# A change to a kernel

A Trainium2 kernel in raw Bass. Each change is traced through the code before it is run; then its result is given, and at the end why.

## The inputs

From the reference program:

~~~python
D_MODEL = 1024
BATCH = 1
SEQ = 512
DEPTH = 1
CHUNK = 64
POOL_WIDTH = 1024
POOL_WINDOWS = (2, 4, 8, 16)
POOL_GROUPS = len(POOL_WINDOWS)
POOL_GROUP_WIDTH = POOL_WIDTH // POOL_GROUPS
HGRN_WIDTH = 1024
HGRN_EXPAND = 128
HGRN_HEADS = HGRN_WIDTH // HGRN_EXPAND
HGRN_HEAD_V = HGRN_WIDTH // HGRN_HEADS
MIX_WIDTH = POOL_WIDTH + HGRN_WIDTH
IN_WIDTH = 2 * POOL_WIDTH + 4 * HGRN_WIDTH
EPS = 1e-6
N_BRANCH = 4
BRANCH_WIDTH = 512
Q_BLOCK = 128
GM_GROUPS = 4
GM_CHUNK = 128
GM_GROUP_DIM = BRANCH_WIDTH // GM_GROUPS
DSA_HEADS = 4
DSA_HEAD_DIM = BRANCH_WIDTH // DSA_HEADS
DSA_LATENT = 128
IDX_HEADS = 4
IDX_DIM = 64
TOPK_MAX = 256
CONV_WIDTH = 3
FOX_HEADS = 4
FOX_HEAD_DIM = BRANCH_WIDTH // FOX_HEADS
W = BRANCH_WIDTH
IN_SPLITS = (
    W, W, W,
    W, DSA_LATENT, IDX_HEADS * IDX_DIM, IDX_DIM, IDX_HEADS, W,
    W, W, W, W,
    W, W, W, FOX_HEADS, W,
    N_BRANCH * D_MODEL,
)
IN_WIDTH_2 = sum(IN_SPLITS)
_drawn_inputs = setup_inputs
def setup_inputs(seed=0):
    out = dict(first_inputs(seed))
    for name, value in second_inputs(seed + 1).items():
        if name != "x":
            out[name + "_2"] = value
    return out
def setup_inputs(seed=0):
    import zlib
    import numpy as np
    out = dict(_drawn_inputs(seed))
    spreads = {}
    factors = {'ada_b': 4.162,
     'pool_scale': 5.148,
     'hgrn_norm_w': 4.024,
     'norm_post_w': 3.37,
     'gm_ln_g_2': 21.889,
     'gm_ln_b_2': 51.127,
     'gm_b_s_2': 10.353,
     'dsa_kv_g_2': 8.0,
     'fox_b_f_2': 29.96}
    for name, (base, spread) in spreads.items():
        noise = np.random.default_rng([zlib.crc32(name.encode()), seed]).standard_normal(out[name].shape)
        drawn = base * np.exp(spread * noise) if base else spread * noise
        out[name] = __import__('jax').numpy.asarray(drawn.astype(out[name].dtype))
    for name, factor in factors.items():
        out[name] = (out[name] * factor).astype(out[name].dtype)
    return out
~~~

## The kernel

This version passes the check below. Parts that the changes do not touch are left out, as marked.

~~~python
import numpy as np
import concourse.bass as bass
from concourse import mybir
from contextlib import ExitStack
P = 128
S = 512
TT = S // P
D = 1024
KT = D // P
HEADS = 8
C = 64
NC = S // C
EPS = 1e-6
U = 1024
RING = 5
# ... lines 16 to 24 left out
ORDER = [u for u in FETCH if u[0] == "fk"]
# ... lines 26 to 32 left out
for kind in ("bs", "bq", "av", "au", "az"):
# ... lines 34 to 36 left out
for kind in ("dq", "dk", "dv", "bz", "dz"):
# ... lines 38 to 40 left out
ORDER += [("w2", j) for j in range(8)]
ADA = ("ada", "gate_ada")
FETCH += ORDER[KT:]
UNIT = {u: n for n, u in enumerate(ORDER)}
USED = [u for u in ORDER if u[0] not in ADA]
STEP = {u: k for k, u in enumerate(USED)}
ADA_RING = 8
# ... lines 48 to 50 left out
WIDTH = {"fk": 7 * P, "pw": 512, "bs": 2 * SIDE}
TOKEN_UNITS = {"i": 4, "wo": 8, "bs": 4, "av": 4, "dv": 4, "w2": 4}
# ... lines 53 to 60 left out
BY_DVE = ("gp", "gh", "pw", "az", "bz", "cz", "dz", "cx", "cb", "br", "w2")
GATE_ORDER = [u for u in USED if u[0] in GATES]
RESULT = {}
FREED = []
_freed = {"act": 0, "dve": 0}
for _kind, _j in USED:
    _per = TOKEN_UNITS.get(_kind, 1)
    if _j % _per:
        continue
    RESULT[_kind, _j // _per] = len(FREED)
    if _kind == "fk" and _j:
        continue
# ... lines 73 to 82 left out
HALVES = [0, 1, 2, 4, 8, 16, 32, 64]
NL = len(HALVES)
_first = STEP["q", 4]
LEVEL_AT = {USED[_first + n]: m for m, n in enumerate([*range(0, 16, 2), 20, 22, 24, 26, 28, 29, 30, 31])}
WIDEN_AT = {USED[STEP[u] + 1]: m for u, m in LEVEL_AT.items()}
assert len(LEVEL_AT) == len(WIDEN_AT) == 2 * NL and STEP["q", 7] < _first + 20 and USED[_first + 33] == ("gh", 0)
B = 32
NS = NL - 2
LEVEL_BANKS = {}
# ... lines 92 to 99 left out
HEAD_AT = {u: n for n, u in enumerate([("gh", j) for j in range(8)] + [("wo", 0), ("wo", 1)])}
# ... lines 101 to 113 left out
TOPK_STEPS = [3, 3, 3, 0, 2, 2, 1, 1, 1, 1, 1, 1] + 15 * [2]
# ... lines 115 to 119 left out
TOGETHER = {("wo", 15): 4, ("bs", 2): 3, ("w2", 7): 2}
# ... lines 121 to 123 left out
def topk_rounds(slot):
    if slot not in range(len(TOPK_STEPS)):
        return []
    first = sum(TOPK_STEPS[:slot])
    return [(1 + i // ROUNDS, i % ROUNDS) for i in range(first, min(first + TOPK_STEPS[slot], 3 * ROUNDS))]
# ... lines 129 to 133 left out
for _name, _n in (("c", 8), ("ada_b", 16), ("pre_w", 8), ("pool_scale", 8), ("lb", 8), ("nw", 1),
                  ("conv_w", 12)):
    PAR[_name] = slice(_at, _at + _n)
    _at += _n
NPAR = _at
def program(nc, dram, out):
    f32, f32r, bf16, i32 = mybir.dt.float32, mybir.dt.float32r, mybir.dt.bfloat16, mybir.dt.int32
    ALU, ACT, AX = mybir.AluOpType, mybir.ActivationFunctionType, mybir.AxisListType
    with ExitStack() as ctx:
# ... lines 143 to 162 left out
        gate_post = at("gate_post", R_GP, [P, D])
# ... lines 164 to 178 left out
        def cols(n):
# ... lines 180 to 182 left out
        ss_h, rstd_h, ss_kv, rstd_kv, ss_o, rstd_o = (cols(n) for n in (4, 4, 4, 4, 8, 8))
        top_max, top_neg, row_sum, row_inv = cols(32), cols(32), cols(32), cols(32)
        bn, bn_mean, rstd_v, cum_q, idx_w, top8, bf_col, pick_f, forget_tok = (
            cols(n) for n in (24, 8, 4, 16, 16, 8, 1, 8, 16))
        x_in = at("x_in", R_V, [P, TT, D])
        ada_raw = [at("ada_raw0", R_K, [P, ADA_RING // 2, U]), at("ada_raw1", R_B, [P, ADA_RING // 2, U])]
        turn_x = at("turn_x", R_H, [P, TT, P])
        squares = at("squares", R_G, [P, D])
# ... lines 191 to 194 left out
        junk = at("junk", R_X, [P, D])
# ... lines 196 to 204 left out
        values = at("values", R_V, [P, TT, D])
# ... lines 206 to 224 left out
        x_again = at("x_again", R_V, [P, TT, D])
        x2_at = at("x2", R_B, [P, TT, D])
        x2 = [x2_at[:, t, :] for t in range(TT)]
        gate_row = at("gate_row", R_HT + 16384, [P, D])
        post_row = at("post_row", R_HT + 20480, [P, D])
        kv_row = at("kv_row", R_H + 8192, [P, P])
        norm_row = at("norm_row", R_H, [P, D])
        x2_normed = at("x2_normed", R_K, [P, TT, D])
        left_squares, y_squares = at("left_squares", R_X, [P, TT, S]), at("y_squares", R_X + 4096, [P, S])
        first_hi, first_lo = at("first_hi", R_G, [P, U], f32r), at("first_lo", R_G + 4096, [P, U], f32r)
        x2_squares = at("x2_squares", R_H + 4096, [P, D])
# ... lines 236 to 274 left out
        final_row = at("final_row", R_K, [P, D])
        assert M + 33024 <= nc.sbuf_usable_end, (M, nc.sbuf_usable_end)
        acc = [ctx.enter_context(nc.psum_tensor(f"acc{n}", [P, S], f32)) for n in range(4)]
        side = [ctx.enter_context(nc.psum_tensor(f"side{n}", [P, S], f32)) for n in range(4)]
        def sem(name):
            return ctx.enter_context(nc.semaphore(name))
# ... lines 281 to 287 left out
        unit_used = sem("unit_used")
        freed = {"act": sem("freed_act"), "dve": sem("freed_dve")}
# ... lines 290 to 313 left out
        left_squared = sem("left_squared")
        tiles_made, f_heads_made = sem("tiles_made"), sem("f_heads_made")
        x2_rstd, x2_norm_made, x2T_made, h2_hi_made, h2_made = (
            sem(n) for n in ("x2_rstd", "x2_norm_made", "x2T_made", "h2_hi_made", "h2_made"))
        small_rows, up_here, spatial_here, masked = sem("small_rows"), sem("up_here"), sem("spatial_here"), sem("masked")
        lat_rstd, lat_made, idxT_made, idxT_copied = sem("lat_rstd"), sem("lat_made"), sem("idxT_made"), sem("idxT_copied")
        dots_made, relu_made, cut_made = sem("dots_made"), sem("relu_made"), sem("cut_made")
        relu_used, sel_made = sem("relu_used"), sem("sel_made")
        latq_made, latq_copied = sem("latq_made"), sem("latq_copied")
        logits_made, max_made, exp_made, probs_made = sem("logits_made"), sem("max_made"), sem("exp_made"), sem("probs_made")
        turned, bank2_read, summed, bank3_read = (
            sem(n) for n in ("turned", "bank2_read", "summed", "bank3_read"))
        bn_made, bn_rstd, v_made, mixed_made, mixed_read = (
            sem(n) for n in ("bn_made", "bn_rstd", "v_made", "mixed_made", "mixed_read"))
        y_final, y_hi_made, y_made = sem("y_final"), sem("y_hi_made"), sem("y_made")
        fgt_made, fgt_abs, fgt_ln, fgt_sum, fgt_hi, fgt_ready = (
# ... lines 330 to 335 stand in the diff
            by, n = FREED[result]
            eng.wait_ge(freed[by], n)
        def wait_read(eng, use):
            copies, n = banks_read(use)
            eng.wait_ge(level_copied if copies == "level" else outer_copied, n)
        def wait_tile(eng, end, t):
            if t < TT - 1:
                eng.wait_ge(tiles_made, (TT - 1) * GROUP_ENDS.index(end) + t + 1)
            else:
                eng.wait_ge(unit_used, STEP[end] + 1)
        def split_at(k):
            if USED[k] == ("bs", 0):
                return first_hi[:, :], first_lo[:, :]
            return w_hi[:, k % SPLITS, :], w_lo[:, k % SPLITS, :]
        def ada_tile(j):
            return ada_raw[j % ADA_RING // 4][:, j % 4, :]
        def gate_e(n):
            return silu_e[:, :] if n < 16 else silu_e2[:, :]
        def level_view(tile, half):
            return tile.rearrange("p (n w) -> p n w", w=2 * half)
        block = ctx.enter_context(nc.Block())
        @block.sync
        def _(sp):
            for kind, j in FETCH:
                if kind == "x":
                    sp.dma_start(x_in[:, j, :], dram["x"][j * P:(j + 1) * P, :]).then_inc(x_here[j], 16)
                    continue
                if kind == "ada":
                    last = j - ADA_RING
                    if last >= 0:
                        sp.wait_ge(ada_summed, ada_count("ada", last))
                        if last == 3:
                            sp.wait_ge(mod_summed, 2)
                    sp.dma_start(ada_tile(j), dram["ada"][j, :, :]).then_inc(ada_in[j % ADA_RING], 16)
                    continue
                n = UNIT[kind, j]
                if n >= RING:
                    last = ORDER[n - RING]
                    if last[0] == "gate_ada":
                        sp.wait_ge(ada_summed, ada_count(*last))
                    else:
                        sp.wait_ge(lo_made, STEP[last] + 1)
                if kind == "gate_ada":
                    src = dram["ada_w"][j * P:(j + 1) * P, 2 * D:3 * D]
                else:
                    src = dram[kind][j if kind != "wo" else j // 8 * 8 + wo_pair(j), :, :]
                width = WIDTH.get(kind, U)
                sp.dma_start(raw[:, n % RING, 0:width], src).then_inc(raw_in[n % RING], 16)
            out_tiles = out.rearrange("(t p) d -> p t d", p=P)
            for t in range(TT):
                sp.wait_ge(left_made, t + 1)
                sp.wait_ge(out_made, t + 1)
                sp.dma_start(out_tiles[:, t, :], x2[t]).then_inc(stored, 16)
            sp.wait_ge(stored, 16 * TT)
        @block.gpsimd
        def _(pool):
# ... lines 392 to 417 left out
            def window_sums(g):
# ... lines 419 to 422 left out
                for r in range(g + 1):
                    dst, shift = sums[r % 2], 1 << r
                    reach += shift
                    ins = nc.gpsimd.tensor_tensor(out=dst[:, :, reach:], in0=src[:, :, reach:],
                                                  in1=src[:, :, reach - shift:16 + S - shift], op=ALU.add)
# ... lines 428 to 439 left out
            pool.wait_ge(unit_used, STEP["gh", 7] + 1)
# ... lines 441 to 447 left out
            for o, name in enumerate(("w_uk", "w_uv")):
# ... lines 449 to 462 left out
            pool.wait_ge(unit_used, STEP["br", 2 * KT - 1] + 1)
            pool.dma_start(final_row[:, :], dram["final_g"].partition_broadcast(P)).then_inc(final_here, 16)
        @block.scalar
        def _(act):
# ... lines 467 to 471 left out
            def split_hi(k):
                kind, j = USED[k]
                n, width = UNIT[kind, j], WIDTH.get(kind, U)
                act.wait_ge(raw_in[n % RING], 16 * (n // RING + 1))
                if k >= SPLITS and (kind, j) != ("bs", 0):
                    act.wait_ge(unit_used, k - SPLITS + 1)
                nc.scalar.activation(split_at(k)[0][:, 0:width], raw[:, n % RING, 0:width], ACT.Copy)\
# ... lines 479 to 486 left out
            def rstd_of_x(t):
                then(nc.scalar.activation(rstd[:, t:t + 1], ss[:, t:t + 1], ACT.Ln, scale=1.0 / D, bias=EPS))
# ... lines 489 to 498 left out
            def copy_xT(kt):
                act.wait_ge(xT_made, kt) if kt < 7 else act.wait_ge(x7_made, 1)
                nc.scalar.activation(hT_full[:, kt, :], (acc + side)[kt][:, :], ACT.Copy).then_inc(xT_copied, 1)
# ... lines 502 to 518 left out
            def copy_out(dst, result, by, **more):
                nc.scalar.activation(dst, acc[result % 4][:, :], ACT.Copy, **more).then_inc(by, 1)
            def enter_second_block():
                def square_y(t):
                    wait_tile(act, ("wo", 15), t)
                    nc.scalar.activation(y_squares[:, :], acc[(RESULT["wo", 1] + t) % 4][:, :], ACT.Square,
                                         accum_out=ss_y[:, 4 + t:5 + t]).then_inc(y_squared, 1)
                def rstd_of_y(t):
                    act.wait_ge(y_squared, t + 1)
                    then(nc.scalar.activation(rstd_y[:, t:t + 1], ss_y[:, 4 + t:5 + t], ACT.Ln, scale=1.0 / D,
                                              bias=ss_y[:, 8 + t:9 + t]))
                    nc.scalar.activation(rstd_y[:, t:t + 1], rstd_y[:, t:t + 1], ACT.Exp, scale=-0.5).then_inc(y_rstd, 1)
                def rstd_of_x2(t):
                    act.wait_ge(x2_made, t + 1)
                    then(nc.scalar.activation(x2_squares[:, :], x2[t], ACT.Square, accum_out=ss_h[:, t:t + 1]))
                    then(nc.scalar.activation(rstd_h[:, t:t + 1], ss_h[:, t:t + 1], ACT.Ln, scale=1.0 / D, bias=EPS))
                    nc.scalar.activation(rstd_h[:, t:t + 1], rstd_h[:, t:t + 1], ACT.Exp, scale=-0.5).then_inc(x2_rstd, 1)
                def upper_h2(t):
                    for n in (2 * t, 2 * t + 1):
                        act.wait_ge(x2T_made, n + 1)
                        half = n % 2
                        nc.scalar.activation(hT_hi[:, 4 * half:4 * half + 4, t * P:(t + 1) * P],
# ... lines 541 to 562 left out
            def side_slot(slot):
# ... lines 564 to 569 left out
                for s in SUM_AT.get(slot, []):
                    if s % 4 == 3:
# ... lines 572 to 577 left out
                        else:
                            tok = slice((q % TT) * P, (q % TT + 1) * P)
                            nc.scalar.activation(y_raw["d"][:, :, tok], side[3][:, :].rearrange("p (h s) -> p h s", s=P),
# ... lines 581 to 623 left out
            def copy_outer(m):
                act.wait_ge(scores_made, m + 1)
                pair, l = m // NL, m % NL
                if l == NS:
                    ps = side[LEVEL_BANKS[m][0] % 4]
                    for b in (0, 2):
                        ins = nc.scalar.activation(blocks(attn[pair], b, b + 1),
                                                   ps[b * B:(b + 1) * B, :].rearrange("p (n s) -> p n s", s=B), ACT.Copy)
# ... lines 632 to 640 left out
            for k, (kind, j) in enumerate(USED):
# ... lines 642 to 653 left out
                if g is not None:
                    act.wait_ge(d_made, g + 1)
                    if g:
                        act.wait_ge(unit_used, STEP["pw", g - 1] + 1)
# ... lines 658 to 672 left out
                if (kind, j) not in EARLIER and (kind, j) not in GROUP_ENDS and k >= KT:
                    act.wait_ge(unit_used, k + 1)
                if (kind, j) == ("fk", KT - 1):
                    for h in range(HEADS - 1):
                        if h < HEADS - 2:
                            act.wait_ge(f_heads_made, h + 1)
                        else:
                            act.wait_ge(unit_used, k + 1)
                        nc.scalar.activation(forget_g[:, h, :], (acc + side)[h][:, :], ACT.Exp, scale=-1.0)\
                            .then_inc(freed["act"] if h < 4 else side_f_read, 1)
                if kind == "f":
                    nc.scalar.activation(forget_g[:, j, :], acc[RESULT[kind, j] % 4][:, :], ACT.Exp, scale=-1.0)\
                        .then_inc(freed["act"], 1)
                if kind == "q":
                    nc.scalar.activation(queries[:, j, :], acc[RESULT[kind, j] % 4][:, :], ACT.Copy)\
                        .then_inc(freed["act"], 1)
                if kind == "u":
                    if j >= 2:
                        act.wait_ge(d_lo_made, j // 2)
                    nc.scalar.activation(u_pad[:, j % 2, 16:], acc[RESULT[kind, j] % 4][:, :], ACT.Copy)\
                        .then_inc(freed["act"], 1)
# ... lines 694 to 701 left out
                if (kind, j % 4) == ("i", 3):
                    act.wait_ge(d_lo_made, 4)
                    for t in range(TT):
                        r = RESULT["i", j // 4] + t
                        wait_tile(act, (kind, j), t)
                        nc.scalar.activation(values[:, t, (j // 4) * S:(j // 4 + 1) * S], acc[r % 4][:, :], ACT.Copy)\
                            .then_inc(freed["act"], 1)
# ... lines 709 to 714 left out
                if (kind, j) == ("wo", 7):
                    for t in range(TT):
                        r = RESULT["wo", 0] + t
                        wait_tile(act, (kind, j), t)
                        nc.scalar.activation(y_left[:, t, :], acc[r % 4][:, :], ACT.Copy).then_inc(freed["act"], 1)
# ... lines 720 to 726 left out
                if (kind, j) == ("bs", 3):
                    for t in range(TT):
                        wait_tile(act, (kind, j), t)
                        nc.scalar.activation(side_tok[:, t, :], acc[(RESULT["bs", 0] + t) % 4][:, 0:SIDE], ACT.Copy)\
                            .then_inc(freed["act"], 1)
# ... lines 732 to 792 left out
                if kind == "ga":
                    if j >= 2:
                        wait_freed(act, RESULT["br", (j - 2) // 2] + j % 2)
                    nc.scalar.activation(sig[:, j % 2, :], acc[r % 4][:, :], ACT.Sigmoid).then_inc(freed["act"], 1)
# ... lines 797 to 801 left out
                if (kind, j) == ("w2", 3):
                    for t in range(TT):
                        wait_freed(act, RESULT["w2", 0] + t)
                        nc.scalar.activation(h_squares[:, t, :], x2[t][:, 0:S], ACT.Square, accum_out=ss_o[:, t:t + 1])\
                            .then_inc(h_sq, 1)
                if (kind, j) == ("w2", 7):
                    act.wait_ge(left_scaled, 1)
                    for t in range(TT):
                        wait_freed(act, RESULT["w2", 1] + t)
# ... lines 811 to 820 left out
        def _(dve):
# ... lines 822 to 826 left out
            def add_ada(kind, j):
# ... lines 828 to 834 left out
                else:
                    nc.vector.scalar_tensor_tensor(out=gate_post[:, :], in0=raw[:, n % RING, :], scalar=silu_c[:, j:j + 1],
                                                   in1=gate_post[:, :], op0=ALU.mult, op1=ALU.add).then_inc(ada_summed, 1)
# ... lines 838 to 878 left out
            def split_lo(k):
                kind, j = USED[k]
                n, width = UNIT[kind, j], WIDTH.get(kind, U)
# ... lines 882 to 888 left out
                hi, lo = split_at(k)
                nc.vector.tensor_tensor(out=lo[:, 0:width], in0=raw[:, n % RING, 0:width],
                                        in1=hi[:, 0:width].bitcast(f32), op=ALU.subtract).then_inc(lo_made, 1)
# ... lines 892 to 908 left out
            def widen_products(m):
# ... lines 910 to 918 left out
                half = HALVES[l]
# ... lines 920 to 925 left out
            def copy_level(m):
                pair, l = m // NL, m % NL
                half, ps, dst = HALVES[l], side[LEVEL_BANKS[m][0] % 4], near[pair]
# ... lines 929 to 941 left out
            def bound_gate(n):
                dve.wait_ge(silu_exp, n + 1)
                nc.vector.tensor_scalar(gate_e(n), gate_e(n), 1.0, 1.0e19, ALU.add, ALU.min).then_inc(silu_bound, 1)
            def finish_gate(n, result, dst):
                dve.wait_ge(silu_sig, n + 1)
                ins = nc.vector.tensor_tensor(out=dst, in0=acc[result % 4][:, :], in1=gate_e(n), op=ALU.mult)
                ins.then_inc(freed["dve"], 1)
# ... lines 949 to 996 left out
            def enter_second_block():
                def make_x2(t):
# ... lines 999 to 1003 left out
                    nc.vector.tensor_tensor(out=x2[t][:, S:D], in0=x2[t][:, S:D], in1=x_again[:, t, S:D], op=ALU.add)\
                        .then_inc(freed["dve"], 1)
                    nc.vector.scalar_tensor_tensor(out=x2[t][:, 0:S], in0=y_left[:, t, :], scalar=rstd_y[:, t:t + 1],
                                                   in1=x_again[:, t, 0:S], op0=ALU.mult, op1=ALU.add).then_inc(x2_made, 1)
# ... lines 1008 to 1013 left out
                def lower_h2(t):
                    for n in (2 * t, 2 * t + 1):
                        dve.wait_ge(h2_hi_made, n + 1)
                        half = n % 2
# ... lines 1018 to 1066 left out
            def make_constants():
# ... lines 1068 to 1075 left out
                for l, half in list(enumerate(HALVES))[1:NS]:
                    then(nc.vector.tensor_scalar(junk[:, 0:B], later[:, :], float(half), None, ALU.is_ge))
                    then(nc.vector.scalar_tensor_tensor(out=level_mask[:, l, :], in0=later[:, :], scalar=float(2 * half),
# ... lines 1079 to 1085 left out
                then(nc.vector.tensor_scalar(one_low, low_b, -1.0, 1.0, ALU.mult, ALU.add))
# ... lines 1087 to 1091 left out
            then(nc.vector.tensor_scalar(tmp8, tmp8, 1.0, None, ALU.add))
# ... lines 1093 to 1096 left out
            nc.vector.tensor_tensor_reduce(out=squares[:, :], in0=x_in[:, 1, :], in1=x_in[:, 1, :], scale=1.0, scalar=0.0,
                                           op0=ALU.mult, op1=ALU.add, accum_out=ss[:, 1:2]).then_inc(x_squared, 1)
# ... lines 1099 to 1103 left out
            nc.vector.tensor_scalar(hT_full[:, 0, :], acc[0][:, :], scale_a[:, 0:1], mod[:, 0:1], ALU.mult, ALU.add)                .then_inc(h_full, 1)
# ... lines 1105 to 1112 left out
            for k, (kind, j) in enumerate(USED):
# ... lines 1114 to 1131 left out
                if before[0] in ("az", "bz", "cz"):
# ... lines 1133 to 1135 left out
                    dve.wait_ge(freed["dve"], FREED[RESULT[before]][1])
# ... lines 1137 to 1164 left out
                for h in GATES_AT.get((kind, j), []):
                    dve.wait_ge(f_sig, h + 1)
                    then(nc.vector.tensor_scalar(forget_g[:, h, :], forget_g[:, h, :], one_low[:, h:h + 1],
                                                 low_b[:, h:h + 1], ALU.mult, ALU.add))
                    nc.vector.tensor_scalar(keys[:, h, :], forget_g[:, h, :], -1.0, 1.0, ALU.mult, ALU.add)\
# ... lines 1170 to 1176 left out
                for h in range(HEADS - 1) if (kind, j) == ("fk", KT - 1) else [7] if kind == "f" else []:
# ... lines 1178 to 1181 left out
                    nc.vector.tensor_scalar(forget_g[:, h, :], forget_g[:, h, :], 1.0, 1.0e19, ALU.add, ALU.min)\
# ... lines 1183 to 1190 left out
                if kind == "pw":
                    dve.wait_ge(unit_used, k + 1)
                    wait_freed(dve, RESULT["gp", 2 * j + 1])
                    for o in range(2):
                        r = RESULT["pw", j] + o
                        nc.vector.scalar_tensor_tensor(out=mix_pool[:, 2 * j + o, :], in0=acc[r % 4][:, :],
                                                       scalar=par[:, PAR["pool_scale"]][:, 2 * j + o:2 * j + o + 1],
                                                       in1=silu_out[:, o, :], op0=ALU.mult, op1=ALU.mult)\
                            .then_inc(freed["dve"], 1)
# ... lines 1200 to 1204 left out
                if (kind, j) == ("wo", 10):
                    dve.wait_ge(gate_summed, 2)
                    dve.wait_ge(rows_here, 32)
                    for o in range(2):
                        half = slice(o * S, (o + 1) * S)
                        then(nc.vector.tensor_tensor(out=gate_row[:, half], in0=side[1 + o][:, :], in1=gate_row[:, half],
                                                     op=ALU.add))
                        then(nc.vector.tensor_tensor(out=gate_post[:, half], in0=gate_row[:, half], in1=post_row[:, half],
                                                     op=ALU.mult))
                    dve.wait_ge(left_squared, TT)
                    nc.vector.tensor_scalar(ss_y[:, 8:12], ss_y[:, 0:4], 1.0 / D, EPS, ALU.mult, ALU.add)\
# ... lines 1216 to 1235 left out
                if kind == "bq" and j:
                    w = (j + 1) * P
                    for h in range(4):
# ... lines 1239 to 1246 left out
                        else:
                            ins = nc.vector.scalar_tensor_tensor(out=sc, in0=relu[:, n % 2, 0:w], scalar=weight, in1=sc,
                                                                 op0=ALU.mult, op1=ALU.add)
# ... lines 1250 to 1260 left out
                if kind == "au" and j < 2:
                    for t in (2 * j, 2 * j + 1):
# ... lines 1263 to 1265 left out
                        nc.vector.scalar_tensor_tensor(out=v_norm[:, t, :], in0=v_norm[:, t, :],
                                                       scalar=rstd_v[:, t:t + 1], in1=ln_rows[:, 1, :],
                                                       op0=ALU.mult, op1=ALU.add).then_inc(v_made, 1)
                if kind == "cx":
                    wait_freed(dve, RESULT["cc", j])
                    dve.wait_ge(unit_used, k + 1)
                    if j == 0:
                        then(nc.vector.memset(conv_in[:, 0:2], 0.0))
                    nc.vector.tensor_tensor(out=conv_in[:, 2:], in0=acc[r % 4][:, :], in1=c_gate[:, :], op=ALU.mult)\
                        .then_inc(freed["dve"], 1)
# ... lines 1276 to 1278 left out
                    for tap in (1, 2):
                        then(nc.vector.scalar_tensor_tensor(out=conv[:, :], in0=conv_in[:, tap:tap + S],
                                                            scalar=taps[:, 4 * tap + j:4 * tap + j + 1], in1=conv[:, :],
                                                            op0=ALU.mult, op1=ALU.add))
                if kind == "cb":
                    dve.wait_ge(unit_used, k + 1)
                    nc.vector.tensor_tensor(out=y_raw["c"][:, j, :], in0=acc[r % 4][:, :], in1=conv[:, :], op=ALU.mult)\
                        .then_inc(freed["dve"], 1)
                if (kind, j) == ("dv", 3):
                    for t in (2, 3):
                        wait_tile(dve, (kind, j), t)
                        nc.vector.tensor_copy(fox_v[:, t, :], acc[(RESULT["dv", 0] + t) % 4][:, :])\
                            .then_inc(freed["dve"], 1)
                slot = k - SLOT0
                side_slot(slot)
                if slot in MIXED_AT:
# ... lines 1295 to 1297 left out
                    nc.vector.tensor_tensor(out=mixed[:, :].rearrange("p (c t) -> p c t", t=P),
                                            in0=side[g % 2][:, :].rearrange("p (c t) -> p c t", t=P),
                                            in1=mix_b[:, g, :].unsqueeze(1).broadcast_to([P, TT, P]), op=ALU.add)\
# ... lines 1301 to 1303 left out
                if slot == FORGET_AT:
                    dve.wait_ge(fgt_made, 1)
                    then(nc.vector.memset(forget_r[:, :].bitcast(f32), 0.0))
                    then(nc.vector.tensor_scalar(forget[:, 0, :], side[0][0:4, :], bf_col[0:4, :], None, ALU.add))
# ... lines 1308 to 1316 left out
                    nc.vector.tensor_tensor_scan(out=forget[:, 0, :], data0=forget[:, 1, :], data1=forget[:, 0, :],
                                                 initial=0.0, op0=ALU.mult, op1=ALU.add).then_inc(fgt_sum, 1)
                    dve.wait_ge(fgt_sum, 1)
                    dve.wait_ge(fgt_hi, 1)
                    then(nc.vector.tensor_tensor(out=forget[:, 1, :], in0=forget[:, 0, :],
                                                 in1=forget_r[0:4, :].bitcast(f32), op=ALU.add))
# ... lines 1323 to 1328 left out
                if kind == "br":
                    dve.wait_ge(unit_used, k + 1)
                    for o in range(2):
                        g = 2 * j + o
                        wait_freed(dve, RESULT["ga", g])
                        first = g % 4 == 0
                        if first and j >= 2:
                            dve.wait_ge(m_made, j // 2)
                        dst = merged[:, :] if first else merged_part[:, :]
                        nc.vector.tensor_tensor(out=dst, in0=acc[(r + o) % 4][:, :], in1=sig[:, g % 2, :], op=ALU.mult)\
                            .then_inc(freed["dve"], 1)
                        wait_freed(dve, r + o)
                        if not first:
                            ins = nc.vector.tensor_tensor(out=merged[:, :], in0=merged[:, :], in1=merged_part[:, :],
                                                          op=ALU.add)
# ... lines 1344 to 1352 left out
                if (kind, j) == ("w2", 3):
                    for t in range(TT):
                        r = RESULT["w2", 0] + t
                        wait_tile(dve, (kind, j), t)
                        nc.vector.tensor_tensor(out=x2[t][:, 0:S], in0=acc[r % 4][:, :], in1=x2[t][:, 0:S],
                                                op=ALU.add).then_inc(freed["dve"], 1)
                if (kind, j) == ("w2", 4):
                    dve.wait_ge(h_sq, 4)
                    dve.wait_ge(final_here, 16)
                    nc.vector.tensor_scalar(rstd_o[:, 4:8], ss_o[:, 0:4], 1.0 / D, EPS, ALU.mult, ALU.add)
                    for t in range(TT):
                        wait_freed(dve, RESULT["w2", 0] + t)
                        ins = nc.vector.tensor_tensor(out=x2[t][:, 0:S], in0=x2[t][:, 0:S], in1=final_row[:, 0:S],
                                                      op=ALU.mult)
                    ins.then_inc(left_scaled, 1)
                if (kind, j) == ("w2", 7):
                    def finish_right(t):
                        dve.wait_ge(h_rstd, t + 1)
                        nc.vector.scalar_tensor_tensor(out=x2[t][:, S:D], in0=x2[t][:, S:D], scalar=rstd_o[:, t:t + 1],
                                                       in1=final_row[:, S:D], op0=ALU.mult, op1=ALU.mult)\
# ... lines 1373 to 1381 stand in the diff
        @block.tensor
        def _(pe):
            def weights(k, first=True):
                if first:
                    pe.wait_ge(lo_made, k + 1)
                return split_at(k)
            def bank(result):
# ... lines 1389 to 1398 stand in the diff
                for kt in range(KT):
                    if kt == 2 and early is not None:
                        early()
                    if kt == KT // 2 and midway is not None:
                        midway()
                    cols = slice(kt * P, (kt + 1) * P)
                    ins = product(ps[:, :], (hi[:, cols], lo[:, cols]), (hT_hi[:, kt, :], hT_lo[:, kt, :]),
                                  kt == 0, kt == KT - 1)
                ins.then_inc(unit_used, 1)
            def token_units(k, kind, j, source, width, x_ready=None, tile_done=None, early=None):
                per, count = TOKEN_UNITS[kind], TOGETHER.get((kind, j), 1)
                for t in range(TT):
                    r = RESULT[kind, j // per] + t
# ... lines 1412 to 1417 stand in the diff
                        ps = bank(r) if first else acc[r % 4]
                        for a in range(2):
                            x = source(2 * ((j - i) % per) + a)
                            cols = slice(a * width, (a + 1) * width)
# ... lines 1422 to 1428 stand in the diff
                        ins.then_inc(tiles_made, 1)
                    if tile_done is not None:
                        tile_done(t)
            def level_scores(m):
                pair, l = m // NL, m % NL
                half = HALVES[l]
                if l == 0:
                    wait_freed(pe, RESULT["q", 4 * pair + 3])
                    pe.wait_ge(f_made, 4 * pair + 4)
                else:
                    pe.wait_ge(level_x, m)
                for use in LEVEL_BANKS[m]:
                    if use >= 4:
                        wait_read(pe, use - 4)
                if m == 0:
                    pe.wait_ge(side_f_read, 3)
                for h in range(4):
                    k, q = keys[:, 4 * pair + h, :], queries[:, 4 * pair + h, :]
                    if half == C:
                        ps = side[LEVEL_BANKS[m][h // 2] % 4]
                        for t in range(TT):
                            n0 = (h % 2 * TT + t) * C
                            ins = nc.tensor.matmul(ps[0:C, n0:n0 + C], k[:, t * P:t * P + C], q[:, t * P + C:(t + 1) * P],
                                                   start=True, stop=True)
                        continue
                    ps = side[LEVEL_BANKS[m][0] % 4]
                    for b in range(S // B):
                        tok = slice(b * B, (b + 1) * B)
                        if half == B:
                            if b % 2:
                                continue
                            width, right = B, q[:, (b + 1) * B:(b + 2) * B]
                        elif half:
                            width, right = B // 2, level_view(q[:, tok], half)[:, :, half:]
                        else:
                            width, right = B, q[:, tok]
                        p0, n0 = b % 4 * B, (h * TT + b // 4) * width
                        ins = nc.tensor.matmul(ps[p0:p0 + B, n0:n0 + width], k[:, tok], right, start=True, stop=True)
# ... lines 1467 to 1485 left out
            def head_output(n):
# ... lines 1487 to 1489 left out
                for t in range(TT):
                    cols = slice(t * P, (t + 1) * P)
                    nc.tensor.matmul(side[3][:, cols], values[:, t, n * P:(n + 1) * P], attn[n // 4][:, n % 4, cols],
                                     start=(t == 0), stop=False)
                pe.wait_ge(states_made, n + 1)
                for c in range(1, TT):
                    cols = slice(c * P, (c + 1) * P)
                    ins = nc.tensor.matmul(side[3][:, cols], states[:, c - 1, :], queries[:, n, cols],
# ... lines 1498 to 1540 left out
            def logits(s):
                q, h = s // 4 % TT, s % 4
                w = (q + 1) * P
                ps = side[s % 2]
                tok = slice(q * P, (q + 1) * P)
                if s >= 2:
                    pe.wait_ge(exp_made, s - 1)
                if s < SPARSE:
# ... lines 1549 to 1552 left out
                    nc.tensor.matmul(ps[:, 0:w], lat_q[:, h, tok], latT[:, 0:w], start=True, stop=False)
                    bias = sel_of[q] if q else causal16[:, :]
                    ins = nc.tensor.matmul(ps[:, 0:w], ident16[:, :], bias, start=False, stop=True)
                else:
# ... lines 1557 to 1560 left out
                    nc.tensor.matmul(ps[:, 0:w], fox_q[:, h, tok], fox_k[:, h, 0:w], start=True, stop=False)
                    nc.tensor.matmul(ps[:, 0:w], pick[:, h:h + 1].broadcast_to([36, P]), forget_r[:, 0:w],
                                     start=False, stop=False)
                    ins = nc.tensor.matmul(ps[:, w - P:w], ident16[:, :], causal16[:, :], start=False, stop=True)
# ... lines 1565 to 1600 left out
            def turn_tile(t, kt):
                return nc.tensor.matmul((acc + side)[kt][:, t * P:(t + 1) * P], x_in[:, t, kt * P:(kt + 1) * P],
                                        turn_x[:, t, :], start=True, stop=True)
            def sum_mod(kt):
# ... lines 1605 to 1610 left out
                for o in range(2):
                    ps = side[3][:, 8 * o + kt:8 * o + kt + 1]
                    for strip in direct:
                        at_ = (strip % 4) * 256 + o * P
                        nc.tensor.matmul(ps, ada_tile(j)[:, at_:at_ + P], silu_c[:, strip:strip + 1],
                                         start=(strip == direct[0]), stop=False)
                    pe.wait_ge(ada_summed, ada_count("ada", j))
                    for a in range(2):
                        ins = nc.tensor.matmul(ps, ada_acc[:, kt % 2, a, o * P:(o + 1) * P], ones[:, 0:1],
                                               start=(a == 0 and not direct), stop=(a == 1))
                ins.then_inc(mod_summed, 1)
            for _ in range(EARLY_WORK):
                nc.tensor.matmul(acc[0][:, 0:P], ident[:, :], ident[:, :], start=True, stop=True)
# ... lines 1624 to 1635 left out
            for k, (kind, j) in enumerate(USED):
                if (kind, j) in EARLIER:
                    continue
                head = HEAD_AT.get((kind, j))
                if kind == "fk":
                    hi, lo = weights(k)
                    pe.wait_ge(h_lo, j + 1)
                    for h in range(HEADS - 1):
                        cols = slice(h * P, (h + 1) * P)
# ... lines 1645 to 1647 left out
                        ins = product((acc + side)[h][:, :], (hi[:, cols], lo[:, cols]), (hT_hi[:, j, :], hT_lo[:, j, :]),
# ... lines 1649 to 1656 left out
                    ins.then_inc(unit_used, 1)
# ... lines 1658 to 1663 left out
                if kind == "br":
                    hi, lo = weights(k)
                    for o in range(2):
                        name = "abcd"[2 * (j % 2) + o]
                        pe.wait_ge(y_made, 1 + FINAL.index((name, 3)))
                        ps = bank(RESULT[kind, j] + o)
                        for kt in range(4):
                            cols = slice((4 * o + kt) * P, (4 * o + kt + 1) * P)
                            ins = product(ps[:, :], (hi[:, cols], lo[:, cols]),
                                          (y_hi[name][:, kt, :], y_lo[name][:, kt, :]), kt == 0, kt == 3)
                    ins.then_inc(unit_used, 1)
                if kind == "w2":
                    pe.wait_ge(m_made, 2 * (j % 4) + 2)
                    token_units(k, kind, j, lambda kt: (m_hi[:, kt, :], m_lo[:, kt, :]), S)
                if kind == "pw":
                    pe.wait_ge(d_lo_made, j + 1)
                    hi, lo = weights(k)
                    for o in range(2):
                        ps = bank(RESULT[kind, j] + o)
                        for a in range(2):
                            cols = slice(a * 256 + o * P, a * 256 + (o + 1) * P)
                            ins = product(ps[:, :], (hi[:, cols], lo[:, cols]), (d_hi[:, a, :], d_lo[:, a, :]),
                                          a == 0, a == 1)
                    ins.then_inc(unit_used, 1)
# ... lines 1688 to 1710 left out
                if (kind, j) == ("bq", 0):
                    pe.wait_ge(lat_made, TT)
                    for t in range(TT):
                        for n, src in enumerate((lat[:, t, :], side_tok[:, t, P:2 * P], side_tok[:, t, 2 * P:3 * P],
# ... lines 1715 to 1792 left out
    arrays["w2"] = strips(a["w_out_2"][0], 512)
# ... lines 1794 to 1811 left out
~~~

## The check

Each version is built for the chip and then run in the instruction-level simulator with its race detector on. The run must end, and the outputs must be finite and agree with the reference within bounds. A version can fail by a data race, a semaphore race, a deadlock, NaN or inf, wrong values, a read of memory that it has not written, or a refusal by the build. The simulator fills memory that was never written with NaN and refuses most reads of bytes that still belong to an earlier tile.

## Change 1, to the kernel above

~~~diff
--- before.py
+++ after.py
@@ -330,6 +330,7 @@
             sem(n) for n in ("fgt_made", "fgt_abs", "fgt_ln", "fgt_sum", "fgt_hi", "fgt_ready"))
         cum_made, cum_read, pick_made = sem("cum_made"), sem("cum_read"), sem("pick_made")
         m_sum, m_hi_made, m_made = sem("m_sum"), sem("m_hi_made"), sem("m_made")
+        half_made = sem("half_made")
         h_sq, h_rstd, left_scaled, left_made, out_made, final_here = (
             sem(n) for n in ("h_sq", "h_rstd", "left_scaled", "left_made", "out_made", "final_here"))
         def wait_freed(eng, result):
@@ -1373,9 +1374,19 @@
                             .then_inc(out_made, 1)
                     for t in range(TT):
                         r = RESULT["w2", 1] + t
-                        wait_tile(dve, (kind, j), t)
-                        nc.vector.tensor_tensor(out=x2[t][:, S:D], in0=acc[r % 4][:, :], in1=x2[t][:, S:D],
-                                                op=ALU.add).then_inc(freed["dve"], 1)
+                        if t < TT - 1:
+                            wait_tile(dve, (kind, j), t)
+                            nc.vector.tensor_tensor(out=x2[t][:, S:D], in0=acc[r % 4][:, :], in1=x2[t][:, S:D],
+                                                    op=ALU.add).then_inc(freed["dve"], 1)
+                        else:
+                            dve.wait_ge(half_made, 1)
+                            nc.vector.tensor_tensor(out=x2[t][:, S:S + 256], in0=acc[r % 4][:, 0:256],
+                                                    in1=x2[t][:, S:S + 256], op=ALU.add)
+                            finish_right(t - 1)
+                            wait_tile(dve, (kind, j), t)
+                            nc.vector.tensor_tensor(out=x2[t][:, S + 256:D], in0=acc[r % 4][:, 256:S],
+                                                    in1=x2[t][:, S + 256:D], op=ALU.add).then_inc(freed["dve"], 1)
+                            continue
                         if t:
                             finish_right(t - 1)
                     finish_right(TT - 1)
@@ -1389,10 +1400,10 @@
                 if result >= 4:
                     wait_freed(pe, result - 4)
                 return acc[result % 4]
-            def product(ps, w, x, first, last):
-                nc.tensor.matmul(ps, w[0], x[0], start=first, stop=False)
-                nc.tensor.matmul(ps, w[0], x[1], start=False, stop=False)
-                return nc.tensor.matmul(ps, w[1], x[0], start=False, stop=last)
+            def product(ps, w, x, first, last, again=False):
+                nc.tensor.matmul(ps, w[0], x[0], start=first, stop=False, skip_group_check=again)
+                nc.tensor.matmul(ps, w[0], x[1], start=False, stop=False, skip_group_check=again)
+                return nc.tensor.matmul(ps, w[1], x[0], start=False, stop=last, skip_group_check=again)
             def panel(k, kind, j, early=None, midway=None):
                 hi, lo = weights(k)
                 ps = bank(RESULT[kind, j])
@@ -1412,6 +1423,21 @@
                     tok = slice(t * P, (t + 1) * P)
                     if x_ready is not None:
                         x_ready(t)
+                    if (kind, j) == ("w2", 7) and t == TT - 1:
+                        for half in range(2):
+                            out_cols = slice(half * (S // 2), (half + 1) * (S // 2))
+                            for i in range(count - 1, -1, -1):
+                                hi, lo = weights(k - i, False)
+                                for a in range(2):
+                                    x = source(2 * ((j - i) % per) + a)
+                                    cols = slice(a * width + out_cols.start, a * width + out_cols.stop)
+                                    ins = product(acc[r % 4][:, out_cols], (x[0][:, tok], x[1][:, tok]),
+                                                  (hi[:, cols], lo[:, cols]), False, i == 0 and a == 1, True)
+                                if half == 1:
+                                    ins.then_inc(unit_used, 1)
+                            if half == 0:
+                                ins.then_inc(half_made, 1)
+                        continue
                     for i in range(count - 1, -1, -1):
                         hi, lo = weights(k - i, t == 0)
                         first, last = (j - i) % per == 0, (j - i) % per == per - 1
@@ -1422,7 +1448,7 @@
                             if early is not None and (t, a) == (1, 0):
                                 early()
                             ins = product(ps[:, 0:width], (x[0][:, tok], x[1][:, tok]), (hi[:, cols], lo[:, cols]),
-                                          first and a == 0, last and a == 1)
+                                          first and a == 0, (last or ((kind, j) == ("w2", 5) and t == TT - 1)) and a == 1)
                         if t == TT - 1:
                             ins.then_inc(unit_used, 1)
                     if (kind, j) in GROUP_ENDS and t < TT - 1:
~~~

### Trace

1. Hunks in order.
 - Hunk 1 adds semaphore `half_made`.
 - Hunk 2 changes the DVE loop at ("w2", 7): for t = 3 the add of `acc[r % 4]` into `x2[3][:, S:D]` becomes two adds, columns 0:256 after `half_made` and 256:512 after `wait_tile`, with `finish_right(2)` between and a `continue`.
 - Hunk 3 gives `product` an `again` flag, passed to the matmuls as `skip_group_check`.
 - Hunk 4 gives `token_units` a branch for ("w2", 7), t = 3, that runs two column halves over units 6 and 7.
 - Hunk 5 sets `stop` on unit ("w2", 5), t = 3, a = 1.

2. Hunk 1: who raises and who waits on `half_made`? One increment, `if half == 0: ins.then_inc(half_made, 1)`, on the last matmul of half 0. One wait, `dve.wait_ge(half_made, 1)`. The value goes 0 to 1 once. The increment sits on the producing matmul itself, and matmuls complete in program order by the Trainium skill (TensorE page), so at 1 every half 0 write of both units has landed. No second increment can meet the wait.

3. Hunk 4, indices. `TOGETHER` has ("w2", 7): 2, so count = 2; `TOKEN_UNITS["w2"]` is 4, so per = 4. For t = 3, r = RESULT["w2", 1] + 3 and the bank is `acc[r % 4]`, declared `[P, S]` in f32: 512 x 4 = 2048 bytes, one whole bank on all 128 partitions. With i = 1, unit 6: a = 0, 1 give x = source(4), source(5). With i = 0, unit 7: source(6), source(7). These are the same sources as the general formula gives.

4. Weight columns: width = S = 512. Half 0 takes a*512 + 0 to a*512 + 256, half 1 takes a*512 + 256 to a*512 + 512. Last trip: a = 1, half 1, 768:1024, inside U = 1024. The output is `[128, 256]`, the moving operand 256 columns, the stationary 128 x 128. Shapes agree.

5. Is a wait on the weights lost, since `weights(k - i, False)` skips `lo_made`? At t = 0 of the same call the old branch runs `weights(k - i, t == 0)` with first true, for both units, earlier on the same queue. `m_made` is waited before the call. The operands are ready.

6. Accumulation. Unit 4 has first true and a = 0 starts with `start=True` over all 512 columns of the tile's bank; unit 5 continues it. Units 6 and 7 then use `start=False`, in both halves. No `start=True` recurs in this bank, so the has_written bits remain set and both halves add onto the partial sum. Each half receives 2 units x 2 strips x 3 products = 12 matmuls, the same set as before. The values are right, in the same order per column.

7. Stop flags: the new condition closes the group at unit 5, t = 3. Half 0 ends with stop at i = 0, a = 1, and half 1 likewise. On the chip stop changes nothing, as the PSUM page measures for `last_mm`. `skip_group_check=again` is there to permit additions to a closed group; its exact builder semantics are not printed. Other callers leave `again=False`.

8. `unit_used`: before, t = 3 raised it once for unit 6 and once for unit 7. Now `if half == 1: ins.then_inc(unit_used, 1)` raises it after i = 1 and after i = 0, also twice. For t = 3 `wait_tile` waits for `STEP[end] + 1`, reached with unit 7's last matmul. The `continue` skips `tiles_made`, which is raised only for t < 3, and `tile_done`, which the w2 call does not pass. Counts hold.

9. Hunk 2, DVE and ACT order. For t = 3: half add, `finish_right(2)`, wait, half add with `freed["dve"]`, `continue`. `finish_right(2)` waits `h_rstd` 3; ACT reaches that after `wait_freed` for tile 2, already raised. ACT for tile 3 needs the fourth `freed`, raised by the second add. Then `finish_right(3)` runs once, after the loop. No cycle, and no `finish_right` call is dropped or doubled.

10. The first half add carries no increment. Does the later `freed` cover it for ACT's read of `x2[3][:, S:S + 256]`? Both adds are on VectorE, which the Trainium skill calls strict FIFO, and the two write disjoint columns. The printed `left_scaled` uses the same shape: only the last of four multiplies is signalled. That comparison proves no rule, but a held increment on a later in-order DVE instruction, with `finish_right(2)` and a wait in between, leaves little room.

11. Now the PSUM access itself. After half 0, PE raises `half_made` and enters half 1 with no wait: no `pe.wait_ge` stands between the halves, and `weights(..., False)` has none. It writes `acc[r % 4][:, 256:512]`. On `half_made` DVE runs `in0=acc[r % 4][:, 0:256]`. Bytes are disjoint, but is the bank? By step 3 the tensor is exactly one bank, so both accesses lie in one bank and all four quadrants.

12. Do they overlap in time? Half 1 is 12 matmuls of 256 columns, roughly 109 ns each warm, about 1.3 µs. The DVE add reads 256 fp32 columns, starting soon after the increment, and takes some hundreds of ns. If DVE is free at that moment it reads in the middle of half 1. Only `wait_tile` for t = 3, after the read, orders DVE behind half 1; nothing orders PE's half 1 behind the read.

13. Is disjointness of columns enough? The Trainium skill's PSUM page says not: a TensorE write and a VectorE read of one bank and quadrant at once raise `PSUM_COLLISION`, at disjoint columns too, and reads then return wrong data. The guard must go by bank and quadrant. The old code read the bank only after `unit_used` showed all of its matmuls done; the split removes that order for the first half.

14. Could DVE arrive late by necessity, after half 1? It has only adds and `finish_right(0)`, `finish_right(1)` ahead of it, and no edge in the code forces it past PE's end. The pair is unordered whatever the timing.

15. Weighing. Counts, indices, accumulation and waits for the split all close. One unordered pair remains: PE writing columns 256:512 of `acc[r % 4]` against DVE reading columns 0:256 of the same bank, certain by the code's edges. The forecast is a PSUM bank conflict reported by the race detector; the doubt is whether the detector judges by bank or by bytes, in which latter case the version would pass.

Verdict before the run: it fails with a data race (chance of passing: 24 in 100).

### Result

The version failed with a data race.

~~~text
PsumBankConflict: PSUM bank conflict (core 0): DVE READ(acc0) and the earlier PE WRITE(acc0) both use PSUM bank 0, partitions 0-31, and nothing orders them: the earlier instruction is PE instruction #5696 and engine DVE is only synchronized with PE instructions through #5684.
Prior Instruction I-11110 :  PE Matmult out=[dt.float32@acc0_set+256:[[512, 128], [1, 256]]] in=[dt.float32r@w_hi_60_set+768:[[4096, 128], [1, 256]], dt.float32r@m_lo_160_set+3968:[[4096, 128], [1, 128]]] start_tensor_calc=False stop_tensor_calc=True tile_size=(128, 128) tile_position=(0, 0)  update:S[unit_used]++1
Current Instruction I-4635 : DVE TensorTensor wait:S[half_made]>=1 out=[dt.float32@x2_103_set+3584:[[4096, 128], [1, 256]]] in=[dt.float32@acc0_set:[[512, 128], [1, 256]], dt.float32@x2_103_set+3584:[[4096, 128], [1, 256]]] op=AluOpType.add 
~~~

## Trying a fix

Step 11 found this: PE #5696 writes `acc0` columns 256:512 while DVE, synchronized through #5684 by `half_made`, reads columns 0:256 of bank 0. Half 1 needs its own bank. `side[0]` serves, idle since `br`; DVE adds the stored partial sum early, then `side[0]`.

~~~diff
--- before.py
+++ after.py
@@ -1381,9 +1381,9 @@
                         else:
                             dve.wait_ge(half_made, 1)
-                            nc.vector.tensor_tensor(out=x2[t][:, S:S + 256], in0=acc[r % 4][:, 0:256],
-                                                    in1=x2[t][:, S:S + 256], op=ALU.add)
+                            then(nc.vector.tensor_tensor(out=x2[t][:, S:D], in0=acc[r % 4][:, :],
+                                                         in1=x2[t][:, S:D], op=ALU.add))
                             finish_right(t - 1)
                             wait_tile(dve, (kind, j), t)
-                            nc.vector.tensor_tensor(out=x2[t][:, S + 256:D], in0=acc[r % 4][:, 256:S],
+                            nc.vector.tensor_tensor(out=x2[t][:, S + 256:D], in0=side[0][:, 0:256],
                                                     in1=x2[t][:, S + 256:D], op=ALU.add).then_inc(freed["dve"], 1)
                             continue
@@ -1427,4 +1427,5 @@
                         for half in range(2):
                             out_cols = slice(half * (S // 2), (half + 1) * (S // 2))
+                            ps = side[0][:, 0:S // 2] if half else acc[r % 4][:, out_cols]
                             for i in range(count - 1, -1, -1):
                                 hi, lo = weights(k - i, False)
@@ -1432,6 +1433,6 @@
                                     x = source(2 * ((j - i) % per) + a)
                                     cols = slice(a * width + out_cols.start, a * width + out_cols.stop)
-                                    ins = product(acc[r % 4][:, out_cols], (x[0][:, tok], x[1][:, tok]),
-                                                  (hi[:, cols], lo[:, cols]), False, i == 0 and a == 1, True)
+                                    ins = product(ps, (x[0][:, tok], x[1][:, tok]), (hi[:, cols], lo[:, cols]),
+                                                  half == 1 and i == count - 1 and a == 0, i == 0 and a == 1, half == 0)
                                 if half == 1:
                                     ins.then_inc(unit_used, 1)
~~~

All writes to the `acc` bank precede `half_made`, and `wait_tile` orders the later read of `side[0]`. The new `start` overwrites old contents there; both adds together give the full sum. `then` orders the second add's read of `x2` after the first. Counts stay unchanged. The risks are a left-out late use of `side[0]`, the group check on its restarted bank, and the left-out body of `then`. They look small. Chance of passing: 86 in 100.

The patched version passed the check.

The run confirms that giving half 1 its own bank passes the check; it was not run on a chip. The patch cures the fault and keeps PE's half 1 free to overlap DVE's early read. It gives up a single add per column: 256:512 are now added twice. That `side[0]` is "idle since `br`", and what `then` does, rest on left-out lines. No run tested the `then` hunk alone. A PE wait for DVE's read between the halves would also mend it, without that overlap.

## Why change 1 failed

The deciding rule is the message's and the PSUM page's: order two engines by bank and quadrant, not by columns. In the kernel before the change, `wait_tile` held the whole add behind `unit_used`, after the last write of the tile.

On a chip (not run) overlap is likely; the page measures an error and mostly wrong read data at disjoint columns too.

The trace in hindsight. The forecast was right. Steps 11 to 13 decided it, and they hold. Step 12's 12 matmuls follow from the code. The matmul the message names, `w_hi` at column 768 with `m_lo` at 3968, is the twelfth of them (unit 7, a = 1, the last of its three products), so the numbers #5684 and #5696 agree with that count. Its 109 ns follows the isolated warm formula, which was not run for these float32r operands.

The doubt in step 15, bank or bytes, is settled: the detector goes by bank. Step 10's doubt concerned the unsignalled first add: the failing run stopped at that add, and the patched version puts it in `then`. Step 9's account of ACT rests partly on left-out lines, as does step 14's list of what precedes the read. No second fault showed.

To carry over. When a change lets another engine read part of a PSUM tile early, check whether PE still writes the same bank and quadrants afterwards: disjoint columns do not separate them, and the read must be ordered behind the last of those writes (a semaphore from it, or from a later matmul or drain on PE, will do), or PE must wait for the read before it makes them, or the write and the read must lie in different banks or different quadrants.
